# A change to a kernel

A Trainium2 kernel in Tile. Each change is traced through the code before it is run; then its result is given, and at the end why.

## The inputs

From the reference program:

~~~python
D_MODEL = 1024
BATCH = 1
SEQ = 1024
DEPTH = 2
N_MIXERS = 2
CONV_EXPAND = 2
CONV_WIDTH = D_MODEL * CONV_EXPAND
CONV_K = 3
HEAD_DIM = 64
HEADS_PER_GROUP = D_MODEL // HEAD_DIM
DILATED_GROUPS = ((128, 1), (512, 4), (2048, 16))
N_GROUPS = len(DILATED_GROUPS)
ATTN_WIDTH = HEADS_PER_GROUP * HEAD_DIM
QKV_COLS = N_GROUPS * 3 * ATTN_WIDTH
BLOCK = 128
N_BUCKETS = 32
MAX_DISTANCE = 2048
EPS = 1e-6
N_CONV_LAYERS = (DEPTH + 1) // 2
N_ATTN_LAYERS = DEPTH // 2
kernel_name = "hybrid_shortconv_dilated_attn_trunk"
_drawn_inputs = setup_inputs
def setup_inputs(seed: int = 0) -> dict:
    key = jax.random.key(seed)
    ks = jax.random.split(key, 12)
    f32 = jnp.float32
    nc, na = N_CONV_LAYERS, N_ATTN_LAYERS
    x = jax.random.normal(ks[0], (BATCH, SEQ, D_MODEL), f32)
    conv_norm = 1.0 + 0.1 * jax.random.normal(ks[1], (nc, D_MODEL), f32)
    conv_w_in = jax.random.normal(ks[2], (nc, D_MODEL, 4 * CONV_WIDTH), f32) * D_MODEL ** -0.5
    conv_w = jax.random.normal(ks[3], (nc, CONV_K, CONV_WIDTH), f32) * CONV_K ** -0.5
    conv_w_out = jax.random.normal(ks[4], (nc, CONV_WIDTH, D_MODEL), f32) * CONV_WIDTH ** -0.5
    attn_norm = 1.0 + 0.1 * jax.random.normal(ks[5], (na, D_MODEL), f32)
    attn_w_in = jax.random.normal(ks[6], (na, D_MODEL, QKV_COLS + ATTN_WIDTH), f32) * D_MODEL ** -0.5
    attn_q_gain = 1.0 + 0.1 * jax.random.normal(ks[7], (na, N_GROUPS, HEAD_DIM), f32)
    attn_k_gain = 1.0 + 0.1 * jax.random.normal(ks[8], (na, N_GROUPS, HEAD_DIM), f32)
    attn_w_out = jax.random.normal(ks[9], (na, ATTN_WIDTH, D_MODEL), f32) * ATTN_WIDTH ** -0.5
    rel_bias = 0.5 * jax.random.normal(ks[10], (N_BUCKETS, N_GROUPS * HEADS_PER_GROUP), f32)
    return {"x": x, "conv_norm": conv_norm, "conv_w_in": conv_w_in, "conv_w": conv_w,
            "conv_w_out": conv_w_out, "attn_norm": attn_norm, "attn_w_in": attn_w_in,
            "attn_q_gain": attn_q_gain, "attn_k_gain": attn_k_gain, "attn_w_out": attn_w_out,
            "rel_bias": rel_bias}
def setup_inputs(seed=0):
    import zlib
    import numpy as np
    out = dict(_drawn_inputs(seed))
    spreads = {}
    factors = {'attn_norm': 4.017, 'attn_q_gain': 8.0, 'attn_k_gain': 8.0}
    for name, (base, spread) in spreads.items():
        noise = np.random.default_rng([zlib.crc32(name.encode()), seed]).standard_normal(out[name].shape)
        drawn = base * np.exp(spread * noise) if base else spread * noise
        out[name] = __import__('jax').numpy.asarray(drawn.astype(out[name].dtype))
    for name, factor in factors.items():
        out[name] = (out[name] * factor).astype(out[name].dtype)
    return out
~~~

## The kernel

This version passes the check below. Parts that the changes do not touch are left out, as marked.

~~~python
import math
from contextlib import ExitStack
import numpy as np
import concourse.bass as bass
import concourse.tile as tile
from concourse import mybir
from concourse._compat import with_exitstack
F32 = mybir.dt.float32
F32R = mybir.dt.float32r
I32 = mybir.dt.int32
AF = mybir.ActivationFunctionType
OP = mybir.AluOpType
AX = mybir.AxisListType
PSUM = bass.MemoryType.PSUM
DRAM = bass.MemoryType.DRAM
P = 128
D = 1024
S = 1024
KT = D // P
HALF = 512
PAD = 64
E = 2048
NE = E // P
H = 16
HP = H // 2
G = 3
EPS = 1e-6
NEG = -1.0e30
@with_exitstack
def trunk(ctx: ExitStack, tc: tile.TileContext, a, out):
    nc = tc.nc
    consts = ctx.enter_context(tc.tile_pool(name="consts", bufs=1))
    dram = ctx.enter_context(tc.tile_pool(name="dram", bufs=1, space=DRAM))
    even = ctx.enter_context(tc.tile_pool(name="even", bufs=1, side="right"))
    nc.gpsimd.memset(even.tile([P, 8], F32, name="even"), 0.0)
    later = []
    def const(name, shape):
        t = consts.tile(shape, F32, name=name)
        later.append((t, name))
        return t
    def load_consts():
        for t, name in later:
            nc.sync.dma_start(t, a[name])
    def raw_row(src):
        raw = wp.tile([P, 1024], F32, name="wraw", tag="wraw", bufs=2)
        nc.sync.dma_start(raw, src)
        return raw
    def rsqrt(pool, src, n, name, y=None):
        if y is None:
            y = pool.tile([P, n], F32, name=name, tag=name)
        t = pool.tile([P, n], F32, name=name + "t", tag=name + "t")
        nc.vector.tensor_scalar(y.bitcast(I32), src.bitcast(I32), -0.5, 1597463007.0, op0=OP.mult, op1=OP.add)
        for _ in range(3):
            nc.vector.tensor_tensor(t, y, y, op=OP.mult)
            nc.vector.scalar_tensor_tensor(t, t, -0.5, src, op0=OP.mult, op1=OP.mult)
            nc.vector.scalar_tensor_tensor(y, t, 1.5, y, op0=OP.add, op1=OP.mult)
        return y
    g1 = consts.tile([P, KT], F32, name="conv_norm")
    nc.sync.dma_start(g1, a["conv_norm"])
    ident = const("ident", [P, P])
    cw = const("conv_w", [P, NE, 3])
    g2 = const("attn_norm", [P, KT])
    swap = const("swap", [P, P])
    gain = const("gain", [P, G, 2])
    ng1 = consts.tile([P, KT], F32, name="ng1")
    ng2 = consts.tile([P, KT], F32, name="ng2")
    nc.vector.tensor_scalar(ng1, g1, -1.0, None, op0=OP.mult)
    ones = consts.tile([P, 1], F32, name="ones")
    nc.gpsimd.memset(ones, 1.0)
    ms2 = consts.tile([P, 8], F32, name="ms2")
    rtok = consts.tile([P, 8], F32, name="rtok")
    er2 = consts.tile([P, 32], F32, name="er2")
    sqacc = consts.tile([P, S], F32, name="sqacc")
    def mean_square(pool, acc, ps, n, view):
        for j in range(n):
            nc.tensor.matmul(ps[:, j:j + 1], view(acc, j), ones, start=True, stop=True)
    def stats(hf, pool, tmp):
        h4 = slice(4 * hf, 4 * hf + 4)
        ps = pool.tile([P, HALF], F32, name="st", tag="st")
        mean_square(tmp, sqacc, ps, 4, lambda t, j: t[:, hf * HALF + j * P:hf * HALF + (j + 1) * P])
        nc.vector.tensor_scalar(ms2[:, h4], ps[:, :4], 1.0 / D, EPS, op0=OP.mult, op1=OP.add)
        rsqrt(tmp, ms2[:, h4], 4, "rt", rtok[:, h4])
    def spread(hf, src, pool):
        cs = slice(hf * HALF, hf * HALF + HALF)
        pb = pool.tile([P, HALF], F32, name="st", tag="st")
        for j in range(4):
            b = hf * 4 + j
            nc.tensor.transpose(pb[:, j * P:(j + 1) * P], src[:, b:b + 1].to_broadcast([P, P]), ident)
        if src is rtok:
            nc.scalar.activation(R1[:, cs], pb, AF.Copy)
        else:
            mt = ftile()
            mc = mt.rearrange("p (c q) -> p c q", q=32)
            nc.vector.transpose(mc, pb.rearrange("p (c q) -> p c q", q=32))
            nc.vector.tensor_scalar(er2[:, hf * 16:(hf + 1) * 16], mc[:, :, 0], 8.0 * EPS, None, op0=OP.mult)
    R1 = sqacc
    x1d = dram.tile([KT, P, S], F32, name="x1d")
    vecd = dram.tile([G, H, 512], F32, name="vecd")
    sk0 = dram.tile([H, P * 385], F32, name="sk0")
    sk1 = dram.tile([H, P * 385], F32, name="sk1")
    sk2 = dram.tile([H, P * 257], F32, name="sk2")
    qkd = dram.tile([HP, G, 2, P, S], F32, name="qkd")
    vd = dram.tile([HP, G, 2, P, HALF], F32, name="vd")
    zd = dram.tile([HP, P, S], F32, name="zd")
    nld = dram.tile([HP, 2, S * 4], F32, name="nld")
    fd = dram.tile([HP, G, 2, S], F32, name="fd")
    ydc = dram.tile([2, NE, P, HALF], F32, name="ydc")
    def half(hf):
        return slice(hf * HALF, hf * HALF + HALF)
    def blk(t, g, b):
        if g == 0:
            return t[:, b * P:(b + 1) * P]
        if g == 1:
            return t.rearrange("p (n s c) -> p c n s", n=2, c=4)[:, b // 2, b % 2]
        return t[:, b * P:(b + 1) * P]
    with tc.tile_pool(name="wq", bufs=1) as wq, tc.tile_pool(name="sle", bufs=1) as sle, \
            tc.tile_pool(name="sl", bufs=1) as sl, \
            tc.tile_pool(name="fp", bufs=1, side="right") as fp, \
            tc.tile_pool(name="pp", bufs=3, space=PSUM) as pp, tc.tile_pool(name="cps", bufs=4, space=PSUM) as cps, tc.tile_pool(name="cst", bufs=1, space=PSUM) as cst:
        R2 = sqacc
        B, X = {}, {}
        def block(slot):
            pool = sle if slot in "ef" else sl
            return pool.tile([P, 4, 2, HALF], F32R, name="blk" + slot, tag="blk" + slot)
        def ftile():
            t = fp.tile([P, HALF], F32, name="f", tag="f", bufs=12)
            return t
        def gtile():
            t = cp.tile([P, HALF], F32, name="g", tag="g", bufs=3)
            return t
        def raw_w(src, parts=1):
            t = wq.tile([P, 1024], F32, name="wr", tag="wr", bufs=2)
            for c in range(parts):
                cs = slice(c * 1024 // parts, (c + 1) * 1024 // parts)
                nc.sync.dma_start(t[:, cs], src[:, cs])
            return t
        def split_w(src):
            t = wq.tile([P, 2, HALF], F32R, name="ws", tag="ws", bufs=8)
            nc.scalar.activation(t[:, 0], src, AF.Copy)
            nc.vector.tensor_tensor(t[:, 1], src, t[:, 0].bitcast(F32), op=OP.subtract)
            return t
        def load_x(hf):
            for kt in range(KT):
                xt = X[hf, kt] = ftile()
                if kt % 4 == 0:
                    B[kt // 4, hf] = block("abfg"[2 * hf + kt // 4])
# ... lines 147 to 159 left out
        def square(hf, kt):
            cs = slice(hf * HALF, hf * HALF + HALF)
            xt = X[hf, kt]
            if kt == 0:
                nc.scalar.activation(sqacc[:, cs], xt, AF.Square)
            else:
                nc.scalar.activation(xt, xt, AF.Square)
                nc.vector.tensor_tensor(sqacc[:, cs], sqacc[:, cs], xt, op=OP.add)
        def mixed(T):
            def x_tile(hf, kt):
                t = ftile()
                nc.sync.dma_start(t, a["x"][hf, kt])
                return t
            def put(n, i, t):
                if i == 0:
                    T[n] = block(" dcef"[n])
                nc.scalar.activation(T[n][:, i, 0], t, AF.Copy)
                nc.vector.tensor_tensor(T[n][:, i, 1], t, T[n][:, i, 0].bitcast(F32), op=OP.subtract)
            fourth = []
            for i in range(4):
# ... lines 180 to 184 left out
                put(2, i, a22)
                nc.vector.scalar_tensor_tensor(a11, a11, ng1[:, i:i + 1], a22, op0=OP.mult, op1=OP.add)
                put(3, i, a11)
                nc.vector.scalar_tensor_tensor(a21, a21, g1[:, i + 4:i + 5], a22, op0=OP.mult, op1=OP.subtract)
# ... lines 189 to 194 left out
        def row_stats(hf):
            cs = slice(hf * HALF, hf * HALF + HALF)
            ps = cst.tile([P, HALF], F32, name="st", tag="st")
            mean_square(cp, sqacc, ps, 4, lambda t, j: t[:, hf * HALF + j * P:hf * HALF + (j + 1) * P])
            ms = cp.tile([P, 4], F32, name="ms", tag="ms")
            nc.vector.tensor_scalar(ms, ps[:, :4], 1.0 / D, EPS, op0=OP.mult, op1=OP.add)
            rts[hf] = rsqrt(cp, ms, 4, "rt")
        def row_spread(hf):
            cs = slice(hf * HALF, hf * HALF + HALF)
            rt = rts[hf]
            pb = cst.tile([P, HALF], F32, name="st", tag="st")
            for j in range(4):
                nc.tensor.transpose(pb[:, j * P:(j + 1) * P], rt[:, j:j + 1].to_broadcast([P, P]), ident)
            nc.scalar.activation(R[:, cs], pb, AF.Copy)
            nc.scalar.activation(R2[:, cs], R[:, cs], AF.Square)
        def tables(v):
            if v == 0:
                nc.gpsimd.dma_start(rel[:32], a["rel_bias"])
                nc.gpsimd.memset(rel[32:33], NEG)
            oh = ftile()[:33]
            nc.gpsimd.dma_start(oh, a["onehot"][v])
            def use():
                pv = cst.tile([P, HALF], F32, name="st", tag="st")
                nc.tensor.matmul(pv[:H], rel[:, v * H:(v + 1) * H], oh, start=True, stop=True)
                vs = ftile()[:H]
                nc.scalar.activation(vs, pv[:H], AF.Copy)
                nc.gpsimd.dma_start(vecd[v], vs)
            return use
        def skew(v, h0):
            sk, w = ((sk0, 384), (sk1, 384), (sk2, 256))[v]
            tc.keep_in_program_order(
                nc.gpsimd.dma_start(sk[h0:h0 + 4].rearrange("h (i m) -> i h m", m=w + 1)[:, :, :w],
                                    vecd[v, h0:h0 + 4][None, :, :w].to_broadcast([P, 4, w])))
        def prepare(s1_, s2_):
            w = {}
            r1, r2 = raw_w(s1_, 2), raw_w(s2_, 2)
            lo_, up_ = slice(0, HALF), slice(HALF, 1024)
            def mix(x, y, op):
                t = wq.tile([P, HALF], F32, name="sr", tag="sr", bufs=3)
                nc.gpsimd.tensor_tensor(t, x, y, op=op)
                return t
# ... lines 236 to 238 left out
            yield w
            s1 = mix(r2[:, lo_], r2[:, up_], OP.add)
            s2 = mix(s1, r1[:, lo_], OP.subtract)
            w[6] = split_w(s2)
# ... lines 243 to 253 left out
        def product(ps, w, b, new, end):
            for k in range(4):
                ws = slice(k * P, k * P + P)
                nc.tensor.matmul(ps, w[:, 0, ws], b[:, k, 0], start=new and k == 0, stop=False,
                                 skip_group_check=not new)
                nc.tensor.matmul(ps, w[:, 0, ws], b[:, k, 1], start=False, stop=False, skip_group_check=not new)
                nc.tensor.matmul(ps, w[:, 1, ws], b[:, k, 0], start=False, stop=end and k == 3,
                                 skip_group_check=not new)
        def copied(ps):
            t = ftile()
            nc.scalar.activation(t, ps, AF.Copy)
            return t
        def added(ps, m):
            nc.vector.tensor_tensor(m, ps, m, op=OP.add)
            return m
        def strassen(sources, pair, between, made):
            w = [list(prepare(*sources[0]))[-1]]
            made()
            last = None
            for n in range(len(sources)):
                now = pair(n, w[n])
                nxt = prepare(*sources[n + 1]) if n + 1 < len(sources) else iter(())
                for at, (name, who) in enumerate(((1, now), (2, now), (4, last), (6, now), (5, now), (3, last), (7, now))):
                    if who is not None:
                        who[name]()
                    between(n, at)
                    got = next(nxt, None)
                    if got is not None and len(w) == n + 1:
                        w.append(got)
                last = now
            last[4]()
            last[3]()
        with tc.tile_pool(name="rp", bufs=1, side="right") as rp, tc.tile_pool(name="cp", bufs=2, side="right") as cp, \
                tc.manual_schedule(engines={mybir.EngineType.PE}):
            R = rp.tile([P, S], F32, name="R")
            rel = cp.tile([33, G * H], F32, name="rel", tag="rel", bufs=1)
            VB, US, TS, SZ = {}, {}, {}, {}
            def vb_of(e):
                if e not in VB:
                    VB[e] = cp.tile([P, 2 + S], F32, name="vb", tag="vb")
                    nc.gpsimd.memset(VB[e][:, 0:2], 0.0)
                return VB[e]
            def gate_z(e, hf, z):
                nc.scalar.activation(z, z, AF.Silu)
                nc.gpsimd.tensor_tensor(z, z, R[:, half(hf)], op=OP.mult)
                SZ[e, hf] = z
            def taps(e, hf):
                t = gtile()
                o, vb = hf * HALF, VB[e]
                nc.scalar.activation(t, vb[:, o:o + HALF], AF.Copy, scale=cw[:, e, 0:1])
                nc.vector.scalar_tensor_tensor(t, vb[:, o + 1:o + 1 + HALF], cw[:, e, 1:2], t, op0=OP.mult, op1=OP.add)
                nc.vector.scalar_tensor_tensor(t, vb[:, o + 2:o + 2 + HALF], cw[:, e, 2:3], t, op0=OP.mult, op1=OP.add)
                TS[e, hf] = t
            def close(e, hf, b):
                t = TS[e, hf]
                nc.vector.tensor_tensor(t, b, t, op=OP.mult)
                nc.gpsimd.tensor_tensor(t, t, SZ[e, hf], op=OP.mult)
                nc.gpsimd.dma_start(ydc[hf, e], t)
            W = {}
            def products(k, hf, pool=cps):
                ps = pool.tile([P, HALF], F32, name="pp", tag="pp")
                for kt in range(KT):
                    w, b = W[k][kt // 4], B[kt // 4, hf]
                    ws = slice(kt % 4 * P, kt % 4 * P + P)
                    nc.tensor.matmul(ps, w[:, 0, ws], b[:, kt % 4, 0], start=(kt == 0), stop=False)
                    nc.tensor.matmul(ps, w[:, 0, ws], b[:, kt % 4, 1], start=False, stop=False)
                    nc.tensor.matmul(ps, w[:, 1, ws], b[:, kt % 4, 0], start=False, stop=(kt == KT - 1))
                return ps
            def evac(e, k, hf, ps):
                cs = half(hf)
                if k == 0:
                    US[e, hf] = ftile()
                    nc.vector.tensor_tensor(US[e, hf], ps, R2[:, cs], op=OP.mult)
                elif k == 1:
                    nc.vector.tensor_tensor(vb_of(e)[:, 2 + hf * HALF:2 + hf * HALF + HALF], ps, US[e, hf], op=OP.mult)
                elif k == 2:
                    z = ftile()
                    nc.vector.tensor_tensor(z, ps, R[:, cs], op=OP.mult)
                    gate_z(e, hf, z)
# ... lines 333 to 335 left out
            def plain_w(e, k, parts):
                r = raw_w(a["conv_w_in"][e, k], parts)
                W[k] = [split_w(r[:, :HALF]), split_w(r[:, HALF:])]
# ... lines 339 to 374 left out
            def pair(n, w):
                e, pr = pairs[n]
                v = {}
                def p1():
                    v["x"] = pp.tile([P, HALF], F32, name="pp", tag="pp")
                    product(v["x"], w[1], B[0, 0], True, True)
                    v["m1"] = copied(v["x"])
                def p2():
                    z = cps.tile([P, HALF], F32, name="pp", tag="pp")
                    product(z, w[2], B[1, 0], True, True)
                    c11 = added(z, v["m1"])
                    if pr == 0:
                        nc.gpsimd.tensor_tensor(c11, c11, R2[:, half(0)], op=OP.mult)
                        US[e, 0] = c11
                    else:
                        nc.gpsimd.tensor_tensor(c11, c11, R[:, half(0)], op=OP.mult)
                        gate_z(e, 0, c11)
                def p6():
                    product(v["x"], w[6], T[2], False, True)
                    v["u2"] = copied(v["x"])
                def p5():
                    v["z"] = cps.tile([P, HALF], F32, name="pp", tag="pp")
                    product(v["z"], w[5], T[1], True, True)
                def p7():
                    product(v["x"], w[7], T[3], False, True)
                    v["c22"] = added(v["z"], copied(v["x"]))
                def p4():
                    product(v["x"], w[4], T[4], False, True)
                    if pr == 0:
                        nc.vector.tensor_tensor(vb_of(e)[:, 2:2 + HALF], v["x"], US[e, 0], op=OP.mult)
                        taps(e, 0)
                    else:
                        close(e, 0, v["x"])
                def p3():
                    product(v["z"], w[3], B[1, 1], False, True)
                    c12 = added(v["z"], v["u2"])
                    if pr == 0:
                        nc.gpsimd.tensor_tensor(c12, c12, R2[:, half(1)], op=OP.mult)
                        nc.vector.tensor_tensor(vb_of(e)[:, 2 + HALF:2 + S], v["c22"], c12, op=OP.mult)
                        taps(e, 1)
                    else:
                        nc.gpsimd.tensor_tensor(c12, c12, R[:, half(1)], op=OP.mult)
                        gate_z(e, 1, c12)
                        close(e, 1, v["c22"])
                return {1: p1, 2: p2, 3: p3, 4: p4, 5: p5, 6: p6, 7: p7}
            use = {}
            def between(n, at):
                e, pr = pairs[n]
                if at or pr:
                    return
                if 3 <= e < 6:
                    use.pop(e - 3)()
                if 2 <= e < 5:
                    use[e - 2] = tables(e - 2)
                if e >= 4:
                    skew((e - 4) // 4, 4 * ((e - 4) % 4))
            strassen([[a["conv_w_in"][e, 2 * pr + i] for i in range(2)] for e, pr in pairs], pair, between,
                     lambda: next(mix))
        with tc.tile_pool(name="ev", bufs=1, side="right", reuse_waits="tile") as ev, tc.tile_pool(name="xb", bufs=1, side="right", reuse_waits="tile") as xb, \
                tc.tile_pool(name="sm", bufs=2, side="right", reuse_waits="tile") as sm, \
                tc.manual_schedule(engines={mybir.EngineType.PE}):
            nc.gpsimd.memset(ev.tile([P, PAD], F32, name="even2", tag="even2"), 0.0)
            nc.vector.tensor_scalar(ng2, g2, -1.0, None, op0=OP.mult)
            Y, part = {}, {}
            def parts_of(dst, i, src, scale=None):
                hi, lo = dst[:, i, 0], dst[:, i, 1]
                if scale is None:
                    nc.scalar.activation(hi, src, AF.Copy)
                    nc.vector.tensor_tensor(lo, src, hi.bitcast(F32), op=OP.subtract)
                else:
                    nc.scalar.activation(hi, src, AF.Copy, scale=scale)
                    nc.vector.scalar_tensor_tensor(lo, src, scale, hi.bitcast(F32), op0=OP.mult, op1=OP.subtract)
            def load_y(hf, q):
                Y[hf, q] = block(("abcd", "gabc")[hf][q])
                for i in range(4):
                    y = ftile()
                    nc.sync.dma_start(y, ydc[hf, 4 * q + i])
                    parts_of(Y[hf, q], i, y)
            def out_w(dt, c):
                r = raw_w(a["conv_w_out"][dt, c], 2)
                return [split_w(r[:, :HALF]), split_w(r[:, HALF:])]
            def x1_tile(hf, kt):
                t = ftile()
                nc.sync.dma_start(t, x1d[kt, :, half(hf)])
                return t
            B, T, V1, V3 = {}, {}, {}, {}
            WO, ps = {}, {}
            def chunk(hf, dt, q):
                if q == 0:
                    ps[dt] = pp.tile([P, HALF], F32, name="pp", tag="pp")
                w, b = WO[dt, q // 2][q % 2], Y[hf, q]
                for k in range(4):
                    ws = slice(k * P, k * P + P)
                    nc.tensor.matmul(ps[dt], w[:, 0, ws], b[:, k, 0], start=(q == k == 0), stop=False)
                    nc.tensor.matmul(ps[dt], w[:, 0, ws], b[:, k, 1], start=False, stop=False)
                    nc.tensor.matmul(ps[dt], w[:, 1, ws], b[:, k, 0], start=False, stop=(q == k == 3))
            def row(hf, dt):
                cs = half(hf)
                xt = ftile()
                nc.sync.dma_start(xt, a["x"][hf, dt])
                x1 = xt
                nc.vector.tensor_tensor(x1, ps[dt], xt, op=OP.add)
                nc.gpsimd.dma_start(x1d[dt, :, cs], x1)
                i = dt % 4
                if hf == 0:
                    if i == 0:
                        B[dt // 4, 0] = block("ef"[dt // 4])
                    parts_of(B[dt // 4, 0], i, x1, g2[:, dt:dt + 1])
                elif dt < 4:
                    if i == 0:
                        T[1] = block("d")
                    t = V1[i] = x1_tile(0, i)
                    nc.vector.tensor_tensor(t, x1, t, op=OP.subtract)
                    nc.scalar.activation(t, t, AF.Copy, scale=g2[:, i:i + 1])
                    parts_of(T[1], i, t)
                else:
                    if i == 0:
                        T[2] = xb.tile([P, 4, 2, HALF], F32R, name="xb", tag="xb")
# ... lines 493 to 495 left out
                    t = V3[i] = x1_tile(0, i)
                    nc.vector.scalar_tensor_tensor(t, t, ng2[:, i:i + 1], V1[i], op0=OP.mult, op1=OP.add)
                if dt == 0:
                    nc.scalar.activation(sqacc[:, cs], x1, AF.Square)
                else:
                    sq = ftile()
                    nc.scalar.activation(sq, x1, AF.Square)
                    nc.gpsimd.tensor_tensor(sqacc[:, cs], sqacc[:, cs], sq, op=OP.add)
            def next_half(q):
                if q == 0:
                    load_y(1, 0)
                    for dt in order[:2]:
                        WO[dt, 0] = out_w(dt, 0)
                else:
                    load_y(1, q)
# ... lines 511 to 516 left out
            for hf in range(2):
# ... lines 518 to 522 left out
                for n, dt in enumerate(order):
# ... lines 524 to 533 left out
                    if hf == 1 and n == 2:
                        stats(0, cst, sm)
                    elif hf == 1 and n == 3:
                        spread(0, rtok, cst)
# ... lines 538 to 546 left out
            def sources(p):
                if p[0] == "qk":
                    return [a["wqk"][p[1], p[2], i] for i in range(2)]
                if p[0] == "v":
                    return [a["wv"][units[p[1] + i]] for i in range(2)]
                return [a["wz"][p[1] + i] for i in range(2)]
            space = {}
            def spare():
                if not space:
                    space["t"] = block("c").rearrange("p a b c -> p (a b c)").bitcast(F32)
                return space["t"]
            def out_tile(which):
                return spare()[:, 2 * S + which * S:3 * S + which * S]
            due = {}
            def pair(n, w):
                p = pairs[n]
                kind = p[0]
                v, u = {}, {}
                def got(col, hf, t, ps=None):
                    cs = half(hf)
                    if kind == "qk":
                        if ps is not None:
                            t = copied(ps)
                        u[col, hf] = t
                        if "st" not in u:
                            u["st"] = sm.tile([P, 2, 32], F32, name="st", tag="st")
                        sq = ftile()
                        nc.scalar.activation(sq, t, AF.Square)
                        nc.vector.tensor_reduce(out=u["st"][:, col, hf * 16:(hf + 1) * 16],
                                                in_=sq.rearrange("p (c q) -> p c q", q=32), op=OP.add, axis=AX.X,
                                                apply_transpose=True)
                    elif kind == "v":
                        vt = spare()[:, col * S + hf * HALF:col * S + hf * HALF + HALF]
                        eng, t, r = (nc.vector, ps, R1[:, cs]) if ps is not None else (nc.gpsimd, t, R1[:, cs])
                        if units[p[1] + col][1] == 2:
                            vt = spare()[:, col * S:col * S + S].rearrange("p (r x i) -> p i x r", r=4, x=4)
                            vt = vt[:, hf * 32:hf * 32 + 32]
                            t, r = (y.rearrange("p (i x r) -> p i x r", x=4, r=4) for y in (t, r))
                        eng.tensor_tensor(vt, t, r, op=OP.mult)
                    else:
                        if ps is not None:
                            t = ftile()
                            nc.vector.tensor_tensor(t, ps, R1[:, cs], op=OP.mult)
                        else:
                            nc.gpsimd.tensor_tensor(t, t, R1[:, cs], op=OP.mult)
                        nc.scalar.activation(t, t, AF.Silu)
                        nc.gpsimd.dma_start(zd[p[1] + col, :, cs], t)
                def norm():
                    pst = cst.tile([P, HALF], F32, name="st", tag="st")
                    nc.tensor.matmul(pst[:, :64], swap, u["st"].rearrange("p w c -> p (w c)"), start=True, stop=True)
                    ag = sm.tile([P, 2, 32], F32, name="ag", tag="ag", bufs=1)
                    nc.vector.scalar_tensor_tensor(ag, pst[:, :64].rearrange("p (w c) -> p w c", w=2), 8.0 / 64,
                                                   er2[:, None, :].to_broadcast([P, 2, 32]), op0=OP.mult, op1=OP.add)
                    ri = rsqrt(sm, ag.rearrange("p w c -> p (w c)"), 64, "ri")
                    hp, g = p[1:]
                    for hf in range(2):
                        for which in range(2):
                            raw = u[which, hf]
                            rb = ftile()
                            nc.vector.transpose(rb.rearrange("p (c q) -> p c q", q=32),
                                                ri[:, which * 32 + hf * 16:which * 32 + (hf + 1) * 16, None]
                                                .to_broadcast([P, 16, 32]))
                            o = out_tile(which)
                            if g == 2:
                                o = o.rearrange("p (c i) -> p i c", c=16)[:, hf * 32:hf * 32 + 32]
                                raw, rb = (y.rearrange("p (i c) -> p i c", c=16) for y in (raw, rb))
                            else:
                                c = (1, 4)[g]
                                m = HALF // c
                                o = o.rearrange("p (c s) -> p s c", c=c)[:, hf * m:hf * m + m]
                                raw, rb = (y.rearrange("p (s c) -> p s c", c=c) for y in (raw, rb))
                            nc.vector.scalar_tensor_tensor(o, raw, gain[:, g, which:which + 1], rb,
                                                           op0=OP.mult, op1=OP.mult)
                    for which in range(2):
                        nc.gpsimd.dma_start(qkd[hp, g, which], out_tile(which))
                def turn(col, q):
                    hp, g = units[p[1] + col]
                    vt = spare()[:, col * S:col * S + S]
                    if q:
                        pv = cps.tile([P, 4, P], F32, name="pp", tag="pp")
                    else:
                        pv = cst.tile([P, 4, P], F32, name="st", tag="st")
                    for i in range(4):
                        nc.tensor.transpose(pv[:, i], blk(vt, g, 4 * q + i), ident)
                    o = ftile()
                    if q:
                        nc.vector.tensor_copy(o, pv.rearrange("p a b -> p (a b)"))
                    else:
                        nc.scalar.activation(o, pv.rearrange("p a b -> p (a b)"), AF.Copy)
                    nc.gpsimd.dma_start(vd[hp, g, q], o)
                if kind == "qk":
                    due[n + 2, 0] = [norm]
                elif kind == "v":
                    for i in range(4):
                        due[n + 2, i + 1] = [lambda i=i: turn(i // 2, i % 2)]
                def p1():
                    v["x"] = pp.tile([P, HALF], F32, name="pp", tag="pp")
                    product(v["x"], w[1], B[0, 0], True, True)
                    v["m1"] = copied(v["x"])
                def p2():
                    z = cps.tile([P, HALF], F32, name="pp", tag="pp")
                    product(z, w[2], B[1, 0], True, True)
                    got(0, 0, added(z, v["m1"]))
                def p6():
                    product(v["x"], w[6], T[2], False, True)
                    v["u2"] = copied(v["x"])
                def p5():
                    v["z"] = cps.tile([P, HALF], F32, name="pp", tag="pp")
                    product(v["z"], w[5], T[1], True, True)
                def p7():
                    product(v["x"], w[7], T[3], False, True)
                    got(1, 1, added(v["z"], copied(v["x"])))
                def p4():
                    product(v["x"], w[4], T[4], False, True)
                    got(1, 0, None, v["x"])
                def p3():
                    product(v["z"], w[3], B[1, 1], False, True)
                    got(0, 1, added(v["z"], v["u2"]))
                return {1: p1, 2: p2, 3: p3, 4: p4, 5: p5, 6: p6, 7: p7}
            def between(n, at):
                if 7 * n + at in rest:
                    for f, i in rest[7 * n + at]:
                        f(i)
                if n == 1 and at == 0:
                    stats(1, cst, sm)
                elif n == 2 and at == 2:
                    spread(1, rtok, cst)
                elif n == 1 and at == 6:
                    spread(1, ms2, cst)
                for f in due.pop((n, at), ()):
                    f()
            def third(i):
                if i == 0:
                    T[3] = block("g")
                parts_of(T[3], i, V3[i])
            def fourth(i):
                if i == 0:
                    T[4] = block("a")
                t, kt = x1_tile(0, i + 4), i + 4
                nc.vector.scalar_tensor_tensor(t, t, g2[:, kt:kt + 1], V1[i], op0=OP.mult, op1=OP.subtract)
                parts_of(T[4], i, t)
            def lower(i):
                if i == 0:
                    B[1, 1] = block("b")
                parts_of(B[1, 1], i, x1_tile(1, i + 4), g2[:, i + 4:i + 5])
            rest = {0: [(third, 0), (third, 1)], 1: [(third, 2)], 2: [(third, 3)], 3: [(fourth, 0), (fourth, 1)],
                    4: [(fourth, 2)], 5: [(fourth, 3), (lower, 0)], 6: [(lower, 1), (lower, 2)], 7: [(lower, 3)]}
            strassen([sources(p) for p in pairs], pair, between, lambda: None)
            for n in range(len(pairs), len(pairs) + 2):
                for at in range(7):
                    for f in due.pop((n, at), ()):
                        f()
    wp = ctx.enter_context(tc.tile_pool(name="wp", bufs=4, reuse_waits="tile"))
    with tc.tile_pool(name="sp", bufs=1, space=PSUM) as sp, tc.tile_pool(name="ptp", bufs=2, space=PSUM) as ptp, \
            tc.tile_pool(name="opp", bufs=2, space=PSUM) as opp, tc.tile_pool(name="pp1", bufs=1, space=PSUM) as pp1, \
            tc.tile_pool(name="fbp", bufs=2, reuse_waits="tile") as fbp, \
            tc.tile_pool(name="ap", bufs=2, reuse_waits="tile") as ap, \
            tc.tile_pool(name="sm", bufs=2, reuse_waits="tile") as sm, \
            tc.manual_schedule(engines={getattr(mybir.EngineType, e)
                                        for e in ("PE", "DVE", "Activation", "Pool", "SP")}):
        def parts_tile():
            t = ap.tile([P, 2, S], F32R, name="y2", tag="y2", bufs=7)
            return t
        QK, VS, SZ, y2, part, ml = {}, {}, {}, {}, {}, {}
        acc = [ap.tile([P, S], F32, name="acc", tag=f"acc{dt}", bufs=1) for dt in range(KT)]
        def loads(hp, g):
            QK[hp, g] = [ap.tile([P, S], F32, name="qk", tag="qk", bufs=6) for _ in range(2)]
            for i in range(2):
                nc.sync.dma_start(QK[hp, g][i], qkd[hp, g, i])
        def load_z(hp):
            SZ[hp] = ap.tile([P, S], F32, name="sz", tag="sz", bufs=2)
            nc.sync.dma_start(SZ[hp], zd[hp])
        def load_v(hp, g):
            VS[hp, g] = ap.tile([P, 8, P], F32, name="V", tag="V", bufs=3)
            for q in range(2):
                nc.sync.dma_start(VS[hp, g][:, 4 * q:4 * q + 4].rearrange("p a b -> p (a b)"), vd[hp, g, q])
        banks = [sp.tile([P, 4, P], F32, name="ps", tag=f"ps{i}") for i in range(3)]
# ... lines 724 to 726 left out
        def scores():
            turns[0] += 1
            return banks[turns[0] % 3]
        O = {}
        flip = [0]
        def copy(dst, src, s):
            flip[0] += 1
            if s == 0 and (flip[0] % 4 == 1 or flip[0] < 44):
                nc.vector.tensor_copy(dst, src)
            else:
                nc.scalar.activation(dst, src, AF.Copy)
        def attention(hp, g):
            u = {}
            lo, up = slice(0, 64), slice(64, 128)
            def prefetch():
                bt = []
                sk, w = ((sk0, 384), (sk1, 384), (sk2, 256))[g]
                for s in range(2):
                    b0 = ap.tile([P, 256], F32, name="bt", tag="bt", bufs=6)
# ... lines 746 to 753 left out
            def begin():
                u["nl"] = sm.tile([P, 8, 4], F32, name="nl", tag="nl", bufs=4)
            def nml(j, s):
                return u["nl"][:, j, s:s + 1], u["nl"][:, j, 2 + s:3 + s]
            def make(js, first):
                c, xs, pts, exps = [], [], [], []
                def A():
# ... lines 761 to 795 left out
                    for s in range(2):
                        xs.append(ap.tile([P, 4, P], F32, name="xs", tag="xs", bufs=6))
                        for cols, j, bs in todo:
# ... lines 799 to 801 left out
                            nc.vector.tensor_tensor_reduce(out=x, in0=flat[s][:, cols],
                                                           in1=u["bt"][s][:, bs], op0=OP.add, op1=OP.min, scale=-1.0,
                                                           scalar=3e38, accum_out=nm)
                def E():
                    for x, nm, L in exps:
                        nc.scalar.activation(x, x, AF.Exp, bias=nm, scale=-1.0, accum_out=L)
                def B():
                    n = len(c)
                    for s in range(2):
                        pt = ptp.tile([P, 4, P], F32, name="pt", tag="pt")
                        for i in range(n):
                            nc.tensor.transpose(pt[:, i], xs[s][:, c[i][0]], ident)
                        pts.append(ap.tile([P, 4, P], F32, name="pts", tag="pts", bufs=6))
                        copy(pts[s][:, :n], pt[:, :n], s)
                def C():
                    for q in ((0, 1) if g == 2 else (js[0] // 4,)):
                        if js[0] == 0 or (g < 2 and js[0] == 4):
                            u["po", q] = opp.tile([P, HALF], F32, name="po", tag="po")
                    V = VS[hp, g]
# ... lines 821 to 837 left out
            def finish(q):
                if q == 0:
                    O[hp, g] = ap.tile([P, S], F32, name="o", tag="o", bufs=5)
                if g == 2:
                    nc.vector.tensor_copy(O[hp, g].rearrange("p (i a h r) -> p h r a i", a=2, h=2, r=4)[:, q],
                                          u["po", q].rearrange("p (r a i) -> p r a i", r=4, a=2))
                else:
                    nc.vector.tensor_copy(O[hp, g][:, half(q)], u["po", q])
            def store():
                if g == 0:
                    nc.gpsimd.dma_start(nld[hp, 0].rearrange("(b t e) -> t b e", b=8, e=4), u["nl"])
                else:
                    nc.gpsimd.dma_start(nld[hp, 1].rearrange("(n s f) -> s n f", n=2, f=16),
                                        u["nl"].rearrange("p (n c) e -> p n (c e)", n=2))
            def fetch_others(g):
                if g == 0:
                    ml[hp] = sm.tile([P, 2, 8, 4], F32, name="ml", tag="ml", bufs=2)
                for a, hs in enumerate((lo, up)):
                    nc.gpsimd.dma_start(ml[hp][hs, g].rearrange("p r e -> p (r e)"),
                                        nld[hp, g].rearrange("(i a k) -> a i k", a=2, k=32)[a])
            def weights():
                mls = ml[hp].rearrange("p g r e -> p r g e")
                nm = u["nl"][:, :, 0:2]
                f = sm.tile([P, 8, 3, 2], F32, name="f", tag="f", bufs=1)
                mx = sm.tile([P, 8, 1, 2], F32, name="mx", tag="mx", bufs=1)
                nc.vector.tensor_tensor(mx[:, :, 0], mls[:, :, 0, 0:2], mls[:, :, 1, 0:2], op=OP.min)
                nc.vector.tensor_tensor(mx[:, :, 0], mx[:, :, 0], nm, op=OP.min)
                nc.vector.tensor_tensor(f[:, :, 0:2], mx.to_broadcast([P, 8, 2, 2]), mls[:, :, :, 0:2], op=OP.subtract)
                nc.vector.tensor_tensor(f[:, :, 2], mx[:, :, 0], nm, op=OP.subtract)
                behind.append(lambda: nc.scalar.activation(f, f, AF.Exp))
                u["f"] = f, mx
            def shares():
                mls = ml[hp].rearrange("p g r e -> p r g e")
                L = u["nl"][:, :, 2:4]
                f, mx = u["f"]
                den = sm.tile([P, 8, 3, 2], F32, name="den", tag="den", bufs=1)
                fo = u["fo"] = sm.tile([P, 3, 2, 8], F32, name="fo", tag="fo", bufs=1)
                nc.vector.tensor_tensor(den[:, :, 0:2], f[:, :, 0:2], mls[:, :, :, 2:4], op=OP.mult)
                nc.vector.tensor_tensor(den[:, :, 2], f[:, :, 2], L, op=OP.mult)
                nc.vector.tensor_tensor(den[:, :, 0], den[:, :, 0], den[:, :, 1], op=OP.add)
                nc.vector.tensor_tensor(mx[:, :, 0], den[:, :, 0], den[:, :, 2], op=OP.add)
                nc.vector.reciprocal(mx, mx)
                nc.vector.tensor_tensor(fo.rearrange("p w s r -> p r w s"), f, mx.to_broadcast([P, 8, 3, 2]), op=OP.mult)
            def store_shares():
                for a, hs in enumerate((lo, up)):
                    nc.gpsimd.dma_start(fd[hp].rearrange("w s (i a r) -> a i w s r", a=2, r=8)[a], u["fo"][hs])
            def spread(w):
                fb = u["fb", w] = fbp.tile([P, S], F32, name="fb", tag="fb") if w else sqacc
                for s, hs in enumerate((lo, up)):
                    nc.gpsimd.dma_start(fb[hs], fd[hp, w, s][None, :].to_broadcast([64, S]))
            def scale(w):
                nc.vector.tensor_tensor(O[hp, w], O[hp, w], u["fb", w], op=OP.mult)
            def add(w):
                nc.gpsimd.tensor_tensor(O[hp, 1], O[hp, 1], O[hp, w], op=OP.add)
            def gate():
                nc.vector.tensor_tensor(SZ[hp], O[hp, 1], SZ[hp], op=OP.mult)
            def high():
                y2[hp] = parts_tile()
                nc.scalar.activation(y2[hp][:, 0], SZ[hp], AF.Copy)
            def low():
                nc.vector.tensor_tensor(y2[hp][:, 1], SZ[hp], y2[hp][:, 0].bitcast(F32), op=OP.subtract)
            def wide():
                for w in (2, 1, 0):
                    t = u["wide", w] = ap.tile([P, S], F32, name="qk", tag="qk", bufs=6)
                    t = t.rearrange("p (r s d) -> p r s d", r=8, s=2)
                    src = u["fo"][:, w].rearrange("p s r -> p r s")[:, :, :, None].to_broadcast([P, 8, 2, 64])
                    if w == 1:
                        nc.scalar.activation(t, src, AF.Copy)
                    else:
                        nc.vector.tensor_copy(t, src)
            def spread_last(hf):
                b0, b1, b2 = (scores().rearrange("p a b -> p (a b)") for _ in range(3))
# ... lines 910 to 922 left out
            def last(hf, i):
# ... lines 924 to 930 left out
                elif i == 1:
                    for w in (2, 0):
                        nc.vector.tensor_tensor(O[hp, 1][:, h], O[hp, 1][:, h], O[hp, w][:, h], op=OP.add)
                    nc.vector.tensor_tensor(z, O[hp, 1][:, h], z, op=OP.mult)
                    if hf == 0:
                        y2[hp] = [ap.tile([P, S], F32R, name="qk", tag="qk", bufs=6) for _ in range(2)]
# ... lines 937 to 952 left out
            if g == 2:
                if hp == HP - 1:
                    steps[-2][3] = steps[-2].pop(LC)
                    end[3] = end.pop(LC)
                    todo = [(2, shares), (2, wide), (3, lambda: spread_last(0)), (3, lambda: last(0, 0)),
                            (3, lambda: last(0, 1))]
                    ending.update(turn=end.pop(LB)[0], weights=weights, spread=spread_last, last=last)
                else:
                    w = 3 if hp < 2 else 2
                    todo = [(2, weights), (3, shares), (3, store_shares), (4, lambda: spread(2)),
                            (4, lambda: spread(1)), (4, lambda: spread(0)), (7, lambda: scale(2)),
                            (8, lambda: scale(1)), (8, lambda: add(2)), (9, lambda: scale(0)),
                            (9, lambda: add(0)), (11, gate), (12, high), (13, low)] if hp == HP - 2 else [
                            (w, weights), (w + 1, shares), (w + 1, store_shares), (w + 3, lambda: spread(2)),
                            (w + 3, lambda: spread(1)), (w + 3, lambda: spread(0)), (w + 7, lambda: scale(2)),
                            (w + 8, lambda: scale(1)), (w + 8, lambda: add(2)), (w + 9, lambda: scale(0)),
                            (w + 9, lambda: add(0)), (13, gate), (14, high), (15, low)]
                for lag, f in todo:
                    end.setdefault(lag, []).append(f)
            return steps, prefetch
        LB, LC = 2, 4
        LD = 15
        W, ending = {}, {}
        def dense(ps, kts, dt, hf, first, last):
            ws, cs = slice(dt * P, dt * P + P), half(hf)
            for kt in kts:
                whi, wlo = W[kt][:, 0], W[kt][:, 1]
                hi, lo = y2[kt] if kt == HP - 1 else (y2[kt][:, 0], y2[kt][:, 1])
                nc.tensor.matmul(ps, whi[:, ws], hi[:, cs], start=first and kt == kts[0], stop=False)
                nc.tensor.matmul(ps, whi[:, ws], lo[:, cs], start=False, stop=False)
                nc.tensor.matmul(ps, wlo[:, ws], hi[:, cs], start=False, stop=last and kt == kts[-1])
        raws = {}
        def fetch(kt):
            raws[kt] = raw_row(a["wo"][kt])
        def split(kt):
            W[kt] = parts_tile()
            nc.scalar.activation(W[kt][:, 0], raws[kt], AF.Copy)
        def split_low(kt):
            nc.vector.tensor_tensor(W[kt][:, 1], raws[kt], W[kt][:, 0].bitcast(F32), op=OP.subtract)
        def residual(dt, hf):
            nc.sync.dma_start(acc[dt][:, half(hf)], x1d[dt, :, half(hf)])
        def bank(name):
            if name in ("pd", "po"):
                return (pp1 if name == "pd" else opp).tile([P, HALF], F32, name=name, tag=name)
            t = scores() if name == "ps" else ptp.tile([P, 4, P], F32, name=name, tag=name)
            return t.rearrange("p a b -> p (a b)")
        sums, behind = [], []
        def some(kts, dt, hf, name):
            ps = bank(name)
            dense(ps, kts, dt, hf, True, True)
            sums.append((ps, acc[dt][:, half(hf)]))
        def add_sums():
            while sums:
                ps, x = sums.pop(0)
                nc.vector.tensor_tensor(x, ps, x, op=OP.add)
        steps, at = [], {}
        for un in units:
# ... lines 1010 to 1016 left out
        def when(k, f, *x):
            begins.setdefault(k, []).append(lambda: f(*x))
# ... lines 1019 to 1022 left out
        for i, (dt, hf) in enumerate(tiles):
# ... lines 1024 to 1061 left out
        def close(ps, dt, hf):
            x = acc[dt][:, half(hf)]
            nc.vector.tensor_tensor(x, ps, x, op=OP.add)
            nc.sync.dma_start(out[dt, :, half(hf)], x)
        last = ending["last"]
        add_sums()
        first = [(dt, hf, bank(name)) for (dt, hf), name in zip(tiles, ("po", "po", "pd", "pt", "pt"))]
        for dt, hf, ps in first:
            dense(ps, (6,), dt, hf, True, False)
        ending["spread"](1)
        last(0, 2)
        last(1, 0)
        for dt, hf, ps in first:
            dense(ps, (7,), dt, hf, False, True)
        last(1, 1)
        for dt, hf, ps in first[:2]:
            close(ps, dt, hf)
        last(1, 2)
        for dt, hf, ps in first[2:]:
            close(ps, dt, hf)
        for i, (dt, hf) in enumerate(tiles[5:]):
# ... lines 1083 to 1085 left out
def t5_bucket(dist):
    d = np.maximum(dist, 1).astype(np.float32)
    large = 16 + (np.log(d / np.float32(16)) / np.float32(math.log(2048 / 16)) * np.float32(16)).astype(np.int32)
    return np.where(dist < 16, dist, np.minimum(large, 31))
def onehots():
    oh = np.zeros((G, 33, 512), np.float32)
    m = np.arange(512)
    n = 127 - m
    for v, (step, dil, ok) in enumerate([
            (255 - m, 1, m < 383),
            (255 - m, 4, m < 383),
            (n, 16, m < 255)]):
        ok = ok & (step >= 0) & (step <= 128)
        row = np.where(ok, t5_bucket(np.clip(step, 0, 128) * dil), 32)
        oh[v, row, m] = 1.0
    return oh
def blocks(w, kt, n):
    k, c = w.shape
    return np.ascontiguousarray(w.reshape(k // (kt * P), kt, P, c // n, n).transpose(3, 0, 2, 1, 4)
                                .reshape(c // n, k // (kt * P), P, kt * n))
def kernel(x, conv_norm, conv_w_in, conv_w, conv_w_out, attn_norm, attn_w_in, attn_q_gain, attn_k_gain, attn_w_out,
# ... lines 1107 to 1118 left out
    arrays = {
# ... lines 1120 to 1129 left out
        "gain": f(np.tile(np.stack([np.asarray(attn_q_gain)[0], np.asarray(attn_k_gain)[0]], 1), (1, 1, 2))
# ... lines 1131 to 1137 left out
    args = {n: nc.dram_tensor(f"in_{n}", v.shape, mybir.dt.from_np(v.dtype), kind="ExternalInput").ap()
            for n, v in arrays.items()}
    o = nc.dram_tensor("out_x", (KT, P, S), F32, kind="ExternalOutput").ap()
# ... lines 1141 to 1145 left out
~~~

## The check

Each version is built for the chip and then run in the instruction-level simulator with its race detector on. The run must end, and the outputs must be finite and agree with the reference within bounds. A version can fail by a data race, a semaphore race, a deadlock, NaN or inf, wrong values, a read of memory that it has not written, or a refusal by the build. The simulator fills memory that was never written with NaN and refuses most reads of bytes that still belong to an earlier tile. Tile gives a tile its slot at its first write; tiles of one tag take their slots in the order in which the code first writes them, while other ready work may be reordered; a deadlock over slots is found when the kernel is built.

## Change 1, to the kernel above

~~~diff
--- before.py
+++ after.py
@@ -45,15 +45,16 @@
         raw = wp.tile([P, 1024], F32, name="wraw", tag="wraw", bufs=2)
         nc.sync.dma_start(raw, src)
         return raw
+    def newton(y, t, src, last):
+        nc.vector.tensor_scalar(y.bitcast(I32), src.bitcast(I32), -0.5, 1597463007.0, op0=OP.mult, op1=OP.add)
+        for i in range(3):
+            nc.vector.tensor_tensor(t, y, y, op=OP.mult)
+            nc.vector.scalar_tensor_tensor(t, t, -0.5, src, op0=OP.mult, op1=OP.mult)
+            nc.vector.scalar_tensor_tensor(y if i < 2 else last, t, 1.5, y, op0=OP.add, op1=OP.mult)
     def rsqrt(pool, src, n, name, y=None):
         if y is None:
             y = pool.tile([P, n], F32, name=name, tag=name)
-        t = pool.tile([P, n], F32, name=name + "t", tag=name + "t")
-        nc.vector.tensor_scalar(y.bitcast(I32), src.bitcast(I32), -0.5, 1597463007.0, op0=OP.mult, op1=OP.add)
-        for _ in range(3):
-            nc.vector.tensor_tensor(t, y, y, op=OP.mult)
-            nc.vector.scalar_tensor_tensor(t, t, -0.5, src, op0=OP.mult, op1=OP.mult)
-            nc.vector.scalar_tensor_tensor(y, t, 1.5, y, op0=OP.add, op1=OP.mult)
+        newton(y, pool.tile([P, n], F32, name=name + "t", tag=name + "t"), src, y)
         return y
     g1 = consts.tile([P, KT], F32, name="conv_norm")
     nc.sync.dma_start(g1, a["conv_norm"])
@@ -594,15 +595,16 @@
                 def norm():
                     pst = cst.tile([P, HALF], F32, name="st", tag="st")
                     nc.tensor.matmul(pst[:, :64], swap, u["st"].rearrange("p w c -> p (w c)"), start=True, stop=True)
-                    ag = sm.tile([P, 2, 32], F32, name="ag", tag="ag", bufs=1)
-                    nc.vector.scalar_tensor_tensor(ag, pst[:, :64].rearrange("p (w c) -> p w c", w=2), 8.0 / 64,
+                    ag, y, t = (pst[:, 64 * i:64 * i + 64] for i in (1, 2, 3))
+                    nc.vector.scalar_tensor_tensor(ag.rearrange("p (w c) -> p w c", w=2),
+                                                   pst[:, :64].rearrange("p (w c) -> p w c", w=2), 8.0 / 64,
                                                    er2[:, None, :].to_broadcast([P, 2, 32]), op0=OP.mult, op1=OP.add)
-                    ri = rsqrt(sm, ag.rearrange("p w c -> p (w c)"), 64, "ri")
+                    ri = sm.tile([P, 64], F32, name="ri", tag="ri")
+                    newton(y, t, ag, ri)
                     hp, g = p[1:]
                     for hf in range(2):
                         for which in range(2):
-                            raw = u[which, hf]
-                            rb = ftile()
+                            raw, rb = u[which, hf], pst
                             nc.vector.transpose(rb.rearrange("p (c q) -> p c q", q=32),
                                                 ri[:, which * 32 + hf * 16:which * 32 + (hf + 1) * 16, None]
                                                 .to_broadcast([P, 16, 32]))
~~~

### Trace

1. The diff, hunk by hunk.
 - Hunk 1: `newton(y, t, src, last)` is taken out of `rsqrt`. Its third pass writes `last` instead of `y`. `rsqrt` now calls `newton(y, <tile>, src, y)`. Tags `name` and `name + "t"` stay in the caller's pool.
 - Hunk 2, first half: in `norm`, the `sm` tile `ag` (tag "ag") goes. `ag, y, t` become `pst[:, 64:128]`, `pst[:, 128:192]` and `pst[:, 192:256]`, all in the single `cst` bank of tag "st". `ri` becomes a direct `sm` tile [P, 64] of tag "ri", and tag "rit" goes.
 - Hunk 2, second half: `rb` is no longer an `ftile()` but all 512 columns of `pst`, in each of the four inner trips.

2. Does `rsqrt` still compute the same for `stats` and `row_stats`? With `last = y`, trip 0 writes `y` (i=0 < 2), trip 1 writes `y`, and trip 2 writes `last`, which is `y`. The seed line is unchanged, and `t` has the same shape, name and tag. For `stats`, `y` is `rtok[:, h4]` and `src` is `ms2[:, h4]`, both in SBUF. The instruction sequence is the old one, so hunk 1 alone alters nothing.

3. Are the new slices in bounds and in one bank? `pst` is [P, 512] fp32, which is 2048 bytes and one bank. Slice i covers bytes 256i to 256i+255, so i = 1, 2, 3 ends at byte 1023. The matmul writes `pst[:, :64]`, bytes 0 to 255. The four areas are disjoint.

4. Are these bytes written before they are read? `ag` is written by the `scalar_tensor_tensor` from `pst[:, :64]`, which the matmul wrote with `start=True`. `y` is written by `tensor_scalar` from `ag.bitcast(I32)`. `t` is written by the first `tensor_tensor`. `ri` is written by the third pass. `er2[:, 16:32]` comes from `spread(1, ms2, cst)` at n=1, at=6, before the earliest `norm`, which is `due[2, 0]`. The code that makes `er2[:, :16]` is in omitted lines that this diff does not touch. Every new read has a writer under the right name.

5. Are the PSUM writes of legal width? `ag`, `t` and `rb` are fp32, and `y.bitcast(I32)` is int32. The PSUM page allows VectorE writes of 4-byte dtypes, and all starts are multiples of 4. The output side is legal.

6. Are the inputs legal? This goes by instruction.
 - `scalar_tensor_tensor(ag, pst[:, :64], 1/8, er2)`: one PSUM tensor and one SBUF tensor. Within the rule.
 - `tensor_scalar(y.bitcast(I32), src.bitcast(I32), ...)`: one tensor, in PSUM. Within the rule.
 - `nc.vector.tensor_tensor(t, y, y, op=OP.mult)`: `in0` is `pst[:, 128:192]` and `in1` is the same slice. Both tensor inputs are in PSUM.
 - `nc.vector.scalar_tensor_tensor(t, t, -0.5, src, ...)`: `t` is `pst[:, 192:256]` and `src` is `ag`, `pst[:, 64:128]`. Both are in PSUM; -0.5 is an immediate.
 - `nc.vector.scalar_tensor_tensor(y if i < 2 else last, t, 1.5, y, ...)`: `t` and `y` are both in PSUM, also in trip 2, where only the output is in SBUF.

   The Trainium skill, on its PSUM page, states that a VectorE instruction may take at most one tensor input from PSUM, and that on trn2 the second of two reads as zeros without an error. Its exceptions are pointer scalars and the inputs of the `MATCH_VALUE_LOAD` pairs. None of the three is among them.

7. Was this already the case before? In the old `norm`, `ag`, `ri` and `rit` were all `sm` tiles in SBUF, so each Newton line read SBUF only. Other printed sites pair one PSUM tensor with an SBUF one: `added(v["z"], copied(v["x"]))` first copies one accumulator to SBUF, and `close(e, 0, v["x"])` multiplies by an SBUF tile. The two-PSUM form is new in this diff, nine instructions per `norm`.

8. What would the values be if these instructions were let through with the chip's behaviour? Trip 0: t = y · 0 = 0. Then t = (0 · -0.5) · 0 = 0, as `src` in second place reads zero. Then y = (0 + 1.5) · 0 = 0. Trips 1 and 2 repeat this, so `ri` is 0 in all 64 columns. `rb` is 0, and the product written through `o` is `raw · gain · 0 = 0`. Every q and k stored in `qkd` is zero. The scores then lose their q·k part and keep only the bias, with gains eight times the base draw lost. No infinity arises; the result would be finite and wrong. So the fault has effect on every `norm`, not just on an edge.

9. The transposes. Does reusing `pst` for four trips lose data? `nc.vector.transpose` reads `ri` (SBUF) and writes `pst` over `ag`, `y` and `t`, all dead by then since `ri` is complete. The consumer `scalar_tensor_tensor(o, raw, gain, rb)` reads `raw` from SBUF, `gain` as a pointer scalar, and `rb` from PSUM: one PSUM tensor. The next trip's transpose is a write after that read of the same tile, tracked by Tile. The shapes [P, 16, 32] against [P, 512] agree, and `rb` is rearranged by `(s c)` or `(i c)` just as the `ftile` was. This half holds.

10. Could holding the `cst` slot longer cause a deadlock? Tag "st" has bufs=1, and the next taker is a `turn`, a `stats` or a `spread` later in the code. Release of `pst` needs only the DVE instructions of this `norm`. Their inputs `u[...]` were produced two pairs earlier, and `out_tile` writes wait on the earlier `qkd` DMA, which no later PE work feeds. There is no cycle. PSUM collisions: the matmul precedes, and only DVE touches the bank until release, which Tile orders.

11. Space: tags "ag" and "rit" vanish from `sm`, and four `ftile` turns per `norm` vanish. SBUF use falls and PSUM is unchanged, so no sum is needed.

12. Weighing. Space, order, initialisation and the transposes hold. The three Newton lines with both tensor inputs in PSUM break a stated operand rule on every schedule. A version with such operands is expected to be stopped by an operand check while it is built, which comes before any value. Should no such check exist, the finite wrong values of step 8 would be the outcome. A pass would need both check and simulator to accept two PSUM reads. The forecast is refusal by the build, with wrong values as the second possibility.

Verdict before the run: the build refuses it (chance of passing: 10 in 100).

### Result

The version was refused by the build.

~~~text
AssertionError: tensor_tensor: in0 and in1 cannot both be in PSUM; an instruction reads at most one non-scalar input from PSUM (copy one to SBUF first)
  line 280, in strassen: between(n, at)
  line 679, in between: f()
  line 603, in norm: newton(y, t, ag, ri)
  line 51, in newton: nc.vector.tensor_tensor(t, y, y, op=OP.mult)
~~~

## Trying a fix

Step 6 found it: in0 and in1 of line 51's `tensor_tensor(t, y, y)`, reached from line 603, are both `pst[:, 128:192]`. The two `scalar_tensor_tensor` lines would follow. Keeping `y` and `ag` in SBUF leaves each line one PSUM input, `t`, at most.

~~~diff
--- before.py
+++ after.py
@@ -596,10 +596,10 @@
                     pst = cst.tile([P, HALF], F32, name="st", tag="st")
                     nc.tensor.matmul(pst[:, :64], swap, u["st"].rearrange("p w c -> p (w c)"), start=True, stop=True)
-                    ag, y, t = (pst[:, 64 * i:64 * i + 64] for i in (1, 2, 3))
+                    ag = sm.tile([P, 64], F32, name="ag", tag="ag", bufs=1)
                     nc.vector.scalar_tensor_tensor(ag.rearrange("p (w c) -> p w c", w=2),
                                                    pst[:, :64].rearrange("p (w c) -> p w c", w=2), 8.0 / 64,
                                                    er2[:, None, :].to_broadcast([P, 2, 32]), op0=OP.mult, op1=OP.add)
                     ri = sm.tile([P, 64], F32, name="ri", tag="ri")
-                    newton(y, t, ag, ri)
+                    newton(ri, pst[:, 64:128], ag, ri)
                     hp, g = p[1:]
                     for hf in range(2):
~~~

`y * y` now reads only `ri` in SBUF; the other two lines pair `t` in PSUM with `ag` or `ri`. Tag "ag" returns at its old size, while "rit" and the `ftile` turns stay gone, so SBUF holds no more than the passing kernel. The unrun parts include the transpose into PSUM and the longer hold of the one "st" slot; the code shows no cycle there, so a pass is likely. Chance of passing: 85 in 100.

The patched version passed the check.

The run confirms that `norm` builds and agrees with the reference with `ag` and `ri` in SBUF, and with `t` and the transposes' output in PSUM; it was not run on a chip. The patch cures the fault for the check and adds no ordering. It gives up two parts of the change: tag "ag" leaving `sm`, and the iterate `y` in PSUM. Both calls of `newton` now pass one tile as `y` and as `last`, so the separate `last` has no use left. The single run did not test the hunks apart.

## Why change 1 failed

The rule that decides the case is a limit on operands: a VectorE instruction takes at most one non-scalar input from PSUM. The builder asserts it, and the Trainium skill's page on PSUM states the same limit. A square counts as two inputs. The seed `tensor_scalar` has one tensor input and was accepted. Before the change `ag`, `ri` and `rit` came from `sm`, all in SBUF, which protected these lines.

On a chip. The build refuses this version, so no program exists and nothing reaches a chip.

The trace in hindsight. Step 6 decided it, and step 7's count of nine per `norm`, three lines by three trips, holds.

Step 10 is false in "the next taker is a `turn`, a `stats` or a `spread`": another `norm`, queued by `due[n + 2, 0] = [norm]`, also takes tag "st". The order of `pairs` is left out, and no cycle follows from this. The same step's "produced two pairs earlier" is false for two of the four `u[...]`: `strassen` runs `p4` and `p3` of a pair as `last` during the next pair, so `u[1, 0]` and `u[0, 1]` come only one pair before the `norm`, still ahead of it.

The result settles step 12's open doubt whether a build check exists. The zeros of step 8 were not run. The patched version keeps `t` and `rb` in PSUM, which bears out step 9 on the transposes and step 10's finding of no deadlock.

To carry over. When scratch tiles of a VectorE computation move from SBUF into PSUM, list both tensor inputs of every instruction that reads them, squares such as `y, y` included, and require that at most one lies in PSUM.
